# A change to a kernel

A Trainium2 kernel in Tile. Each change is traced through the code before it is run; then its result is given, and at the end why.

## The inputs

From the reference program:

~~~python
D_MODEL = 1024
BATCH = 1
SEQ = 256
DEPTH = 1
D_MIX = D_MODEL
D_MLSTM = D_MIX // 2
D_DIFF = D_MIX - D_MLSTM
ML_HEADS = 4
ML_HD = D_MLSTM // ML_HEADS
CONV_W = 4
CHUNK = 128
DA_HEADS = 4
DA_VD = D_DIFF // DA_HEADS
DA_QD = DA_VD // 2
Q_BLOCK = 128
REL_BUCKETS = 32
REL_MAX_DIST = 128
N_GROUPS = 4
EXP_PER_GROUP = 8
N_EXPERTS = N_GROUPS * EXP_PER_GROUP
TOP_K_FINE = 2
D_FF_EXP = 512
EPS = 1e-6
SUBLN_EPS = 1e-5
IN_COLS = 3 * D_MLSTM + 3 * D_DIFF
kernel_name = 'hybrid_mlstm_diffattn_hmoe'
_drawn_inputs = setup_inputs
def setup_inputs(seed: int = 0) -> dict:
    key = jax.random.key(seed)
    ks = jax.random.split(key, 32)
    f32 = jnp.float32
    def nrm(k, shape, sc):
        return jax.random.normal(k, shape, f32) * sc
    L = DEPTH
    b_i = nrm(ks[7], (L, ML_HEADS), 0.1)
    b_f = jnp.linspace(3.0, 6.0, ML_HEADS, dtype=f32)[None, :] + nrm(ks[8], (L, ML_HEADS), 0.01)
    return {
        'x': nrm(ks[0], (BATCH, SEQ, D_MODEL), 1.0),
        'w_in': nrm(ks[1], (L, D_MODEL, IN_COLS), D_MODEL ** -0.5),
        'conv_w': nrm(ks[2], (L, CONV_W, D_MLSTM), CONV_W ** -0.5),
        'conv_b': nrm(ks[3], (L, D_MLSTM), 0.01),
        'w_mq': nrm(ks[4], (L, ML_HEADS, ML_HD, ML_HD), ML_HD ** -0.5),
        'w_mk': nrm(ks[5], (L, ML_HEADS, ML_HD, ML_HD), ML_HD ** -0.5),
        'w_mgate': nrm(ks[6], (L, 3 * D_MLSTM, 2 * ML_HEADS), 0.1 * (3 * D_MLSTM) ** -0.5),
        'b_mgate': jnp.concatenate([b_i, b_f], axis=-1),
        'm_norm_g': 1.0 + nrm(ks[9], (L, D_MLSTM), 0.02),
        'm_skip': 1.0 + nrm(ks[10], (L, D_MLSTM), 0.02),
        'lambda_qk': nrm(ks[11], (L, 4, DA_QD), 0.1),
        'da_norm_g': 1.0 + nrm(ks[12], (L, DA_VD), 0.02),
        'rel_bias': nrm(ks[13], (REL_BUCKETS, DA_HEADS), 0.2),
        'w_out': nrm(ks[14], (L, D_MIX, D_MODEL), D_MIX ** -0.5),
        'norm1_g': 1.0 + nrm(ks[15], (L, D_MODEL), 0.02),
        'norm2_g': 1.0 + nrm(ks[16], (L, D_MODEL), 0.02),
        'w_rg': nrm(ks[17], (L, D_MODEL, N_GROUPS), D_MODEL ** -0.5),
        'b_rg': nrm(ks[18], (L, N_GROUPS), 0.01),
        'w_re': nrm(ks[19], (L, D_MODEL, N_GROUPS, EXP_PER_GROUP), D_MODEL ** -0.5),
        'b_re': nrm(ks[20], (L, N_GROUPS, EXP_PER_GROUP), 0.01),
        'w_eg': nrm(ks[21], (L, N_EXPERTS, D_MODEL, D_FF_EXP), D_MODEL ** -0.5),
        'w_eu': nrm(ks[22], (L, N_EXPERTS, D_MODEL, D_FF_EXP), D_MODEL ** -0.5),
        'w_ed': nrm(ks[23], (L, N_EXPERTS, D_FF_EXP, D_MODEL), D_FF_EXP ** -0.5),
        'normf_g': 1.0 + nrm(ks[24], (D_MODEL,), 0.02),
    }
def setup_inputs(seed=0):
    import zlib
    import numpy as np
    out = dict(_drawn_inputs(seed))
    spreads = {}
    factors = {'conv_b': 3.477,
     'm_norm_g': 13.716,
     'm_skip': 27.27,
     'da_norm_g': 11.427,
     'b_rg': 15.374,
     'b_re': 20.548,
     'normf_g': 8.111,
     'norm2_g': 5.242}
    for name, (base, spread) in spreads.items():
        noise = np.random.default_rng([zlib.crc32(name.encode()), seed]).standard_normal(out[name].shape)
        drawn = base * np.exp(spread * noise) if base else spread * noise
        out[name] = __import__('jax').numpy.asarray(drawn.astype(out[name].dtype))
    for name, factor in factors.items():
        out[name] = (out[name] * factor).astype(out[name].dtype)
    return out
~~~

## The kernel

This version passes the check below. Parts that the changes do not touch are left out, as marked.

~~~python
import math
from contextlib import ExitStack
import numpy as np
import concourse.bass as bass
import concourse.tile as tile
from concourse import mybir
from concourse._compat import with_exitstack
F32 = mybir.dt.float32
BF16 = mybir.dt.bfloat16
F32R = mybir.dt.float32r
I32 = mybir.dt.int32
U32 = mybir.dt.uint32
AF = mybir.ActivationFunctionType
OP = mybir.AluOpType
AX = mybir.AxisListType
P = 128
S = 256
NT = 2
D = 1024
KD = 8
H = 4
NE = 32
NR = 36
NG = 4
EPG = 8
FF = 512
CAP = 64
NEG = -1.0e30
BIG = 1.0e4
EPS = 1e-6
SUB_EPS = 1e-5
LAM_INIT = 0.2
SET_EXP_LN = "natural_log_exp_and_others"
NWA, NWB, NWZ = 6, 11, 4
NPJ = 4
NST = 4
NWARM, NW1, NW2, NW3 = 11, 4, 14, 4
NL = 3
A_ID, A_COL, A_N = 0, 128, 128 + 45
R_CW, R_CB, R_MN, R_MS, R_DA, R_N1, R_N2 = 0, 16, 20, 24, 28, 29, 37
B_TRI, B_ONE, B_IO, B_IG, B_WR, B_RB, B_N2, B_NF, B_N = 0, 128, 256, 320, 352, 640, 676, 684, 812
M_WQ, M_WK, M_WG, M_SEL, M_BG, M_BKT, M_REL, M_LAM, M_MASK, M_N = 0, 512, 1024, 1408, 1444, 1445, 1829, 1833, 2089, 2345
def packed(i):
# ... lines 44 to 53 left out
    b[:, B_ONE:B_ONE + P] = 1.0
    b[:, B_IO:B_IO + CAP] = np.arange(CAP)
    b[:, B_IG:B_IG + NE] = np.arange(NE) // EPG
    wr = b[:, B_WR:B_WR + KD * NR].reshape(P, KD, NR)
    wr[:, :, :NG] = i["w_rg"].reshape(KD, P, NG).transpose(1, 0, 2)
    wr[:, :, NG:] = i["w_re"].reshape(KD, P, NE).transpose(1, 0, 2)
    b[:, B_RB:B_RB + NG] = i["b_rg"].reshape(1, NG)
    b[:, B_RB + NG:B_RB + NR] = i["b_re"].reshape(1, NE)
    b[:, B_N2:B_N2 + KD] = i["norm2_g"].reshape(P, KD)
    b[:KD, B_NF:B_NF + P] = i["normf_g"].reshape(KD, P)
    m = np.zeros((P, M_N), np.float32)
    m[:, M_MASK:M_MASK + P] = np.where(p[:, None] <= p[None, :], 0.0, NEG)
# ... lines 66 to 68 left out
    for j in range(8):
        m[j::32, M_SEL + (j if j < 4 else 28 + j)] = 1.0
    m[0:4, M_BG], m[32:36, M_BG] = i["b_mgate"].reshape(8)[0:4], i["b_mgate"].reshape(8)[4:8]
    n = 255 - np.arange(384)
# ... lines 73 to 76 left out
    for j in range(384):
        m[bkt[j] if n[j] >= 0 else 32, M_BKT + j] = 8.0 if n[j] >= 0 else NEG
    m[:32, M_REL:M_REL + H] = i["rel_bias"]
    m[32, M_REL:M_REL + H] = 1.0
    m[:, M_LAM:M_LAM + 256] = i["lambda_qk"].reshape(1, 256)
    return {"pack_a": a, "pack_b": b, "pack_m": m}
@with_exitstack
def kernel_body(ctx: ExitStack, tc: tile.TileContext,
                       x, w_in, w_out, w_eg, w_eu, w_ed, pack_a, pack_b, pack_m, out, dbg=None):
    nc = tc.nc
    V, A, G, T, SY = nc.vector, nc.scalar, nc.gpsimd, nc.tensor, nc.sync
    PS = bass.MemoryType.PSUM
    def dap(t, off, ap):
        return bass.AP(tensor=t.tensor, offset=t.offset + off, ap=ap)
    cp = ctx.enter_context(tc.tile_pool(name="cp", bufs=1, side="left"))
    wa = ctx.enter_context(tc.tile_pool(name="wa", bufs=NWA, side="left"))
    dr = ctx.enter_context(tc.tile_pool(name="dr", bufs=1, space=bass.MemoryType.DRAM))
    bx = ExitStack()
    p1, p2, p3, p4 = (bx.enter_context(tc.tile_pool(name=f"p{i}", bufs=1, side="left")) for i in range(1, 5))
    bj, bz = ExitStack(), ExitStack()
    psj = bj.enter_context(tc.tile_pool(name="psj", bufs=1, space=PS, side="left"))
    pz = bz.enter_context(tc.tile_pool(name="pz", bufs=1, side="right"))
    py = bz.enter_context(tc.tile_pool(name="py", bufs=1, side="right"))
    ps = bz.enter_context(tc.tile_pool(name="ps", bufs=1, space=PS, side="right"))
    A.preload_act_table_set(SET_EXP_LN)
    warm = cp.tile([P, P], BF16, name="warm")
    V.memset(warm, 0.0)
    ca = cp.tile([P, A_N], F32, name="ca")
    cb = cp.tile([P, B_N], F32, name="cb")
    cm = p1.tile([P, M_MASK], F32, name="cm")
    mask = p2.tile([P, S], F32, name="mask")
    xs = p4.tile([P, NT, D], F32, name="xs")
# ... lines 109 to 114 left out
    def col(i):
        return ca[:, A_COL + i:A_COL + i + 1]
    def pj():
        return psj.tile([P, 512], F32, name="pj", tag="pj", bufs=NPJ)
    def pm():
        return ps.tile([P, 512], F32, name="pm", tag="pm", bufs=8 - NPJ)
    def t4(shape, dt=F32, name="t4"):
        return p1.tile(shape, dt, name=name, tag="t4", bufs=2)
    behind = [None]
    def rstd_of(ss, n, scale, eps):
        v = cp.tile([P, n], F32, name="rs_v", tag="rs_v", bufs=4)
        r = cp.tile([P, n], F32, name="rs_r", tag="rs_r", bufs=4)
        y = cp.tile([P, n], F32, name="rs_y", tag="rs_y", bufs=4)
        o = cp.tile([P, n], F32, name="rs_o", tag="rs_o", bufs=6)
        V.tensor_scalar(v, ss, scale, eps, op0=OP.mult, op1=OP.add)
        A.activation(r, v, AF.Ln)
        behind[0] = A.activation(r, r, AF.Exp, scale=-0.5)
        V.scalar_tensor_tensor(y, r, -1.0, r, op0=OP.mult, op1=OP.mult)
        V.tensor_scalar(r, r, 0.5, None, op0=OP.mult)
        V.tensor_tensor(y, y, v, op=OP.mult)
        V.scalar_tensor_tensor(o, y, 3.0, r, op0=OP.add, op1=OP.mult)
        return o
    def row_of(c, pool, name):
        p_ = pm()
        for t in range(NT):
            T.matmul(p_[:, t * P:(t + 1) * P], c[:, t:t + 1].to_broadcast([P, P]), ident, start=True, stop=True)
        r = pool.tile([P, S], F32, name=name)
        V.tensor_copy(r, p_[:, :S])
        return r
    def w_half():
        return wa.tile([P, 4, 512], F32, name="w", tag="w")
    def keep_warm(n, pw, after=None):
        wide = warm[:, None, :].to_broadcast([P, 4, P])
        for _ in range(n):
            if after is None:
                T.matmul(pw, warm, wide, start=True, stop=True)
            else:
                with tc.issue_after(after.ins):
                    after = T.matmul(pw, warm, wide, start=True, stop=True)
    keep_warm(NWARM, pm())
    NIN = 3 * D
    blocks = {}
    def load_block(c0, pieces=1):
        hs = []
        for hf in range(2):
            w = w_half()
            n = 4 // pieces
            for i in range(pieces):
                SY.dma_start(w[:, i * n:(i + 1) * n],
                             dap(w_in, (4 * hf + i * n) * P * NIN + c0, [[NIN, P], [P * NIN, n], [1, 512]]))
            hs.append(w)
        blocks[c0] = hs
    load_block(0, 2)
    SY.dma_start(cm, pack_m[:, :M_MASK])
# ... lines 169 to 171 left out
    hH = p3.tile([P, KD, S], F32R, name="hH")
    hL = p3.tile([P, KD, S], F32R, name="hL")
    ss1 = p4.tile([P, NT], F32, name="ss1")
    def split(raw):
        wh = pz.tile([P, 512], F32R, name="wh", tag="wh", bufs=NST)
        wl = pz.tile([P, 512], F32R, name="wl", tag="wl", bufs=NST)
        with tc.high_priority():
            A.activation(wh, raw, AF.Copy)
            V.tensor_tensor(wl, raw, wh.bitcast(F32), op=OP.subtract)
        return wh, wl
    def x_T(k2):
        pt = pm()
        for t in range(NT):
            for j in range(2):
                k = 2 * k2 + j
                T.transpose(pt[:, j * S + t * P:j * S + (t + 1) * P], xs[:, t, k * P:(k + 1) * P], ident)
        for j in range(2):
            k = 2 * k2 + j
            A.activation(hH[:, k], pt[:, j * S:(j + 1) * S], AF.Copy, scale=col(R_N1 + k))
            V.scalar_tensor_tensor(hL[:, k], pt[:, j * S:(j + 1) * S], col(R_N1 + k), hH[:, k].bitcast(F32),
                                   op0=OP.mult, op1=OP.subtract)
    def proj_T(c0):
        o = [pj() for _ in range(2)]
        for k2 in range(4):
            if c0 == 0:
                x_T(k2)
            for k in (2 * k2, 2 * k2 + 1):
                wh, wl = split(blocks[c0][k // 4][:, k % 4])
                for m in range(4):
                    om = o[m // 2][:, (m % 2) * S:(m % 2 + 1) * S]
                    cs = slice(m * P, (m + 1) * P)
                    T.matmul(om, wh[:, cs], hH[:, k], start=(k == 0 and m % 2 == 0), stop=False,
                             skip_group_check=True)
                    T.matmul(om, wh[:, cs], hL[:, k], start=False, stop=False, skip_group_check=True)
                    T.matmul(om, wl[:, cs], hH[:, k], start=False, stop=(k == KD - 1), skip_group_check=True)
        return [o[m // 2][:, (m % 2) * S:(m % 2 + 1) * S] for m in range(4)]
    def proj_tok(c0):
        o = [pj() for _ in range(NT)]
        for k in range(KD):
            wh, wl = split(blocks[c0][k // 4][:, k % 4])
            for t in range(NT):
                ts = slice(t * P, (t + 1) * P)
                T.matmul(o[t], hH[:, k, ts], wh, start=(k == 0), stop=False)
                T.matmul(o[t], hL[:, k, ts], wh, start=False, stop=False)
                T.matmul(o[t], hH[:, k, ts], wl, start=False, stop=(k == KD - 1))
        return o
    cpad = t4([P, H, S + 3], name="cpad")
    V.memset(cpad[:, :, 0:3], 0.0)
    cT = py.tile([P, H, S], F32, name="cT", tag="cT")
    o = proj_T(0)
    load_block(1536)
    for t in range(NT):
        A.activation(t4([P, D], name="sq"), xs[:, t], AF.Square, accum_out=ss1[:, t:t + 1])
    r1 = rstd_of(ss1, NT, 1.0 / D, EPS)
    R1 = row_of(r1, py, "R1")
    with tc.high_priority():
        pt = pm()
        T.matmul(pt[:H, :384], cm[:33, M_REL:M_REL + H], cm[:33, M_BKT:M_BKT + 384], start=True, stop=True)
        brow = p1.tile([H, 384], F32, name="brow")
        V.tensor_copy(brow, pt[:H, :384])
        bdr = dr.tile([H, P, 384], F32, name="bdr")
        SY.dma_start(bdr, brow[:, None, :].to_broadcast([H, P, 384]))
        bt = p2.tile([P, H, S], F32, name="bt")
# ... lines 235 to 242 left out
    for h2 in range(2):
        hs = slice(2 * h2, 2 * h2 + 2)
        A.activation(sg[:, hs], cT[:, hs], AF.Exp, scale=-1.0)
        A.activation(sg[:, hs], sg[:, hs], AF.Ln, bias=1.0)
# ... lines 247 to 249 left out
    ld = p4.tile([P, 2], F32, name="ld")
    lp = p1.tile([P, 2, 64], F32, name="lp")
# ... lines 252 to 254 left out
    nlam = p4.tile([P, 1], F32, name="nlam")
    V.tensor_tensor(nlam, ld[:, 1:2], ld[:, 0:1], op=OP.subtract)
    V.tensor_scalar(nlam, nlam, -LAM_INIT, None, op0=OP.add)
    va = p2.tile([P, NT, H, P + 1], F32, name="va")
# ... lines 259 to 263 left out
    qk = p2.tile([P, H, 2, S], F32, name="qk")
    qT, kT = qk[:, :, 0], qk[:, :, 1]
    for h in range(H):
        pq = pm()
        T.matmul(pq[:, :S], cm[:, M_WQ + h * P:M_WQ + (h + 1) * P], cT[:, h], start=True, stop=True)
        T.matmul(pq[:, S:], cm[:, M_WK + h * P:M_WK + (h + 1) * P], cT[:, h], start=True, stop=True)
        (V.tensor_copy if h % 2 else A.copy)(qk[:, h], pq.rearrange("p (i s) -> p i s", i=2))
    vT = t4([P, H, S], name="vT")
    for h2 in range(2):
# ... lines 273 to 283 left out
    gp = p1.tile([P, S], F32, name="gp")
# ... lines 285 to 287 left out
    def gt(name):
        return p1.tile([4, S], F32, name=name)
    gi, gf, ga, bb, mm = (gt(n) for n in ("gi", "gf", "ga", "bb", "mm"))
    lf, ones_r = ga, one[:4, 0:1].to_broadcast([4, S])
    nm = p2.tile([4, S], F32, name="nm")
# ... lines 293 to 295 left out
    A.activation(ga, ga, AF.Exp, scale=-1.0)
    A.activation(ga, ga, AF.Ln, bias=1.0)
    V.scalar_tensor_tensor(lf, gf, 0.0, ga, op0=OP.min, op1=OP.subtract)
    aa = p1.tile([4, 2, S], F32, name="aa")
# ... lines 300 to 308 left out
    ac = p4.tile([P, 2, NT, H], F32, name="ac")
    V.tensor_copy(ac, pt[:, :16].rearrange("p (i t h) -> p i t h", i=2, t=NT))
    enm = p4.tile([P, NT, H], F32, name="enm")
    A.activation(enm, ac[:, 1], AF.Exp, scale=-1.0)
    qdT = p2.tile([P, H, S], F32, name="qdT")
    kdT = p2.tile([P, H, S], F32, name="kdT")
    o = proj_T(1536)
    load_block(2560)
    for h in range(H):
        V.tensor_tensor(qdT[:, h], o[h], R1, op=OP.mult)
    o = proj_T(2048)
    load_block(1024)
    for h in range(H):
        V.tensor_tensor(kdT[:, h], o[h], R1, op=OP.mult)
    vd = p3.tile([P, NT, 512], F32, name="vd")
    o = proj_tok(2560)
    wo = []
    for j in range(2):
        for kk in (1, 0):
            w = w_half()
            SY.dma_start(w, dap(w_out, kk * 4 * P * D + j * 512, [[D, P], [P * D, 4], [1, 512]]))
            wo.append(w)
    for t in range(NT):
        A.activation(vd[:, t], o[t], AF.Copy, scale=r1[:, t:t + 1])
    hn = py.tile([P, NT, H, P + 1], F32, name="hn", tag="hn")
    st6 = p4.tile([P, H, NT, 6], F32, name="st6")
    mv = p4.tile([P, H, NT, 2], F32, name="mv")
    r_h = p4.tile([P, H, NT], F32, name="r_h")
    v_h = p4.tile([P, H, NT], F32, name="v_h")
    Es = []
    for h in range(H):
        pM = pm()
        T.matmul(pM[:, :S], ident[:4, h:h + 1].to_broadcast([4, P]), nm, start=True, stop=True)
        E = p2.tile([P, S + P], F32, name="E", tag="E", bufs=H)
        V.scalar_tensor_tensor(E[:, :S], pM[:, :S], ac[:, 0, 0, h:h + 1], mask, op0=OP.add, op1=OP.add)
        V.scalar_tensor_tensor(E[:, S:], pM[:, P:S], ac[:, 0, 1, h:h + 1], mask[:, :P], op0=OP.add, op1=OP.add)
        A.activation(E, E, AF.Exp)
        Es.append(E)
    yH = pz.tile([P, KD, S], F32R, name="yH")
    yL = pz.tile([P, KD, S], F32R, name="yL")
    tq = (slice(0, P), slice(P, P + S))
    mx = p4.tile([P, H, 2, NT], F32, name="mx")
    sm_ = p4.tile([P, H, 2, NT], F32, name="sm_")
    sr = p4.tile([P, H, 2, NT], F32, name="sr")
    ls = []
    for h in range(H):
        l = p4.tile([P, 2, S + P], F32, name="l", tag="l", bufs=H)
        ls.append(l)
        pq = [pm(), pm()]
        for t in range(NT):
            for c in range(2):
                cs = slice(c * 64, (c + 1) * 64)
                T.matmul(pq[c][:, tq[t]], qdT[cs, h, t * P:(t + 1) * P], kdT[cs, h, :(t + 1) * P],
                         start=True, stop=True)
        for t in range(NT):
# ... lines 364 to 372 left out
        V.reciprocal(sr[:, h], sm_[:, h])
        V.scalar_tensor_tensor(sr[:, h, 1], sm_[:, h, 0], nlam, sr[:, h, 1], op0=OP.mult, op1=OP.mult)
        for t in range(NT):
            V.scalar_tensor_tensor(l[:, 0, tq[t]], l[:, 1, tq[t]], sr[:, h, 1, t:t + 1], l[:, 0, tq[t]],
                                   op0=OP.mult, op1=OP.add)
    sd = p4.tile([P, H, NT], F32, name="sd")
    pos = []
    for h in range(H):
        pT = pm()
        for i in range(3):
            T.transpose(pT[:, i * P:(i + 1) * P], ls[h][:, 0, i * P:(i + 1) * P], ident)
        aT = ls[h][:, 1]
        A.activation(aT, pT[:, :S + P], AF.Copy)
        if h % 2 == 0:
            po2_ = pm()
        po = po2_[:, (h % 2) * S:(h % 2 + 1) * S]
        pos.append(po)
        vs = slice(h * P, (h + 1) * P)
        T.matmul(po[:, :P], aT[:, :P], vd[:, 0, vs], start=True, stop=True)
        T.matmul(po[:, P:S], aT[:, P:S], vd[:, 0, vs], start=True, stop=False)
        T.matmul(po[:, P:S], aT[:, S:], vd[:, 1, vs], start=False, stop=True)
        for t in range(NT):
            A.activation(p4.tile([P, P], F32, name="sq2", tag="sq2", bufs=2), po[:, t * P:(t + 1) * P], AF.Square,
                         accum_out=sd[:, h, t:t + 1])
    yd = [None] * H
    for h2 in range(2):
        hs = slice(2 * h2, 2 * h2 + 2)
        V.tensor_tensor(sd[:, hs], sd[:, hs], sr[:, hs, 0], op=OP.mult)
        V.tensor_tensor(sd[:, hs], sd[:, hs], sr[:, hs, 0], op=OP.mult)
# ... lines 402 to 404 left out
        for h in (2 * h2, 2 * h2 + 1):
            yd[h] = ls[h][:, 0, :S]
            for t in range(NT):
                V.tensor_scalar(yd[h][:, t * P:(t + 1) * P], pos[h][:, t * P:(t + 1) * P],
                                r_d[:, 2 * (h % 2) + t:2 * (h % 2) + t + 1], 1.0 - LAM_INIT, op0=OP.mult, op1=OP.mult)
    for h2 in range(2):
        pt = pm()
        for h in (2 * h2, 2 * h2 + 1):
            q = (h % 2) * S
            for t in range(NT):
                T.transpose(pt[:, q + t * P:q + (t + 1) * P], yd[h][:, t * P:(t + 1) * P], ident)
        hs = slice(H + 2 * h2, H + 2 * h2 + 2)
        pt = pt.rearrange("p (h s) -> p h s", h=2)
        A.activation(yH[:, hs], pt, AF.Copy, scale=col(R_DA))
# ... lines 419 to 424 left out
    for h in range(H):
        W = Es[h]
        pv = pj()[:, :NT * (P + 1)].rearrange("p (t d) -> p t d", t=NT)
        T.matmul(pv[:, 0], W[:, :P], va[:, 0, h], start=True, stop=True)
        T.matmul(pv[:, 1], W[:, P:S], va[:, 0, h], start=True, stop=False)
        T.matmul(pv[:, 1], W[:, S:], va[:, 1, h], start=False, stop=True)
        (V.tensor_copy if h % 2 else A.copy)(hn[:, :, h], pv)
        for t in range(NT):
            V.bn_stats(st6[:, h, t], hn[:, t, h, :P])
# ... lines 434 to 440 left out
    s_h = rstd_of(v_h.rearrange("p h t -> p (h t)"), H * NT, 1.0, EPS).rearrange("p (h t) -> p h t", h=H)
    V.tensor_tensor(s_h, s_h, r_h, op=OP.mult)
    for h in range(H):
        for t in range(NT):
            V.tensor_scalar(hn[:, t, h, :P], hn[:, t, h, :P], mv[:, h, t, 0:1], s_h[:, h, t:t + 1],
                            op0=OP.subtract, op1=OP.mult)
    o = proj_T(1024)
    zs = py.tile([P, H, S], F32, name="zs", tag="zs")
    for h in range(H):
        V.tensor_tensor(zs[:, h], o[h], R1, op=OP.mult)
    for h2 in range(2):
        hs = slice(2 * h2, 2 * h2 + 2)
        A.activation(zs[:, hs], zs[:, hs], AF.Exp, scale=-1.0)
        A.activation(zs[:, hs], zs[:, hs], AF.Ln, bias=1.0)
        A.activation(zs[:, hs], zs[:, hs], AF.Exp, scale=-1.0)
    for h in range(H):
# ... lines 457 to 459 left out
        tm = py.tile([P, S], F32, name="tm", tag="tm", bufs=2)
# ... lines 461 to 466 left out
    pacc = ctx.enter_context(tc.tile_pool(name="pacc", bufs=1, space=PS, side="left", reuse_waits="tile"))
    acc = [[pacc.tile([P, 512], F32, name=f"acc{j}{t}") for t in range(NT)] for j in range(2)]
    for j in range(2):
        for t in range(NT):
            T.matmul(acc[j][t], ident, xs[:, t, j * 512:(j + 1) * 512], start=True, stop=False, skip_group_check=True)
    bx.close()
    wbs = [ctx.enter_context(tc.tile_pool(name=f"wb{i}", bufs=1, side="left", reuse_waits="tile"))
           for i in range(NWB)]
    xc = ctx.enter_context(tc.tile_pool(name="xc", bufs=1, side="left", reuse_waits="tile"))
    ss2 = cp.tile([P, NT, 2], F32, name="ss2")
    trib = cp.tile([P, P], BF16, name="trib")
    oneb = cp.tile([P, P], BF16, name="oneb")
    V.tensor_copy(trib, tri)
    V.memset(oneb, 1.0)
    x1 = [py.tile([P, NT, 512], F32, name="x1", tag=n) for n in ("cT", "zs")]
    x1c = xc.tile([P, NT, KD, P], F32, name="x1c")
    wr = cb[:, B_WR:B_WR + KD * NR].rearrange("p (k n) -> p k n", k=KD)
    wrg = py.tile([P, KD, NR], F32, name="wrg")
    V.tensor_tensor(wrg, wr, ca[:, A_COL + R_N2:A_COL + R_N2 + KD, None].to_broadcast([P, KD, NR]), op=OP.mult)
    pl, pw = pm(), pm()
    def keep_x1(j, after):
        with tc.issue_after(after.ins):
            for t in range(NT):
                A.copy(x1c[:, t, :, j * 64:(j + 1) * 64],
                       x1[j][:, t].rearrange("p (q k) -> p k q", k=KD))
    for j in range(2):
        js = slice(j * 512, (j + 1) * 512)
        po = acc[j]
        n = 0
        for kk in (1, 0):
            for k in range(4 * kk, 4 * kk + 4):
                wh, wl = split(wo[2 * j + 1 - kk][:, k % 4])
                for t in range(NT):
                    ts = slice(t * P, (t + 1) * P)
                    T.matmul(po[t], yH[:, k, ts], wh, start=False, stop=False, skip_group_check=True)
                    T.matmul(po[t], yL[:, k, ts], wh, start=False, stop=False, skip_group_check=True)
                    T.matmul(po[t], yH[:, k, ts], wl, start=False, stop=(n == KD - 1), skip_group_check=True)
                n += 1
        for t in range(NT):
            V.tensor_copy(x1[j][:, t], po[t])
        x1T = py.tile([P, 4, S], F32, name="x1T", tag="hn")
        for h2 in range(2):
# ... lines 509 to 521 left out
        for t in range(NT):
            A.activation(py.tile([P, 512], BF16, name="tm", tag="tm", bufs=2), po[t], AF.Square,
# ... lines 524 to 526 left out
        if j == 0:
            lg0 = cp.tile([P, NT, NR], F32, name="lg0")
# ... lines 529 to 534 left out
    def sm(name, n, dt=F32):
        return cp.tile([P, NT, n], dt, name=name)
# ... lines 537 to 560 left out
    oh2 = cp.tile([P, NT, 2, NE], F32, name="oh2")
# ... lines 562 to 566 left out
    T.matmul(pr_[:, :NE], trib, oh[:, 0], start=True, stop=True)
    T.matmul(pr_[:, NE:2 * NE], oneb, oh[:, 0], start=True, stop=False)
    pe = T.matmul(pr_[:, NE:2 * NE], trib, oh[:, 1], start=False, stop=True)
    keep_warm(NW3, pw, pe)
    rk = sm("rk", NE)
# ... lines 572 to 585 left out
    mp = ctx.enter_context(tc.tile_pool(name="mp", bufs=1, side="right", reuse_waits="tile"))
    psm = ctx.enter_context(tc.tile_pool(name="psm", bufs=4, space=PS, side="right", reuse_waits="tile"))
    def pmm():
        return psm.tile([P, 512], F32, name="pmm", tag="pmm", bufs=4)
    pgu = po2 = pmm
    wzs = [ctx.enter_context(tc.tile_pool(name=f"wz{i}", bufs=1, side="right", reuse_waits="tile"))
           for i in range(NWZ)]
    order = [wa] + wbs[:7] + [wa] + wbs[7:9] + [wa] + wbs[9:] + [wa] * 3 + wzs
    count = [0]
    def load_w(src, ee, hf, pieces):
        w = []
        for _ in ee:
            w.append(order[count[0] % len(order)].tile([P, 4, 512], F32, name="w", tag="w"))
            count[0] += 1
        w = [v.rearrange("p a b -> p (a b)") for v in w]
        n = 2048 // pieces
        for i in range(pieces):
            for v, e in zip(w, ee):
                SY.dma_start(v[:, i * n:(i + 1) * n], dap(src, e * D * FF + hf * 2048 + i * n, [[4096, P], [1, n]]))
        return w
    def slots(n, G_, Gw):
        pt = pmm()
        for t in range(NT):
            T.transpose(pt[:n, t * P:(t + 1) * P], G_[:, t], ident)
        for i, g in enumerate((G_, Gw)):
            for t in range(NT):
                T.matmul(pt[:n, S + i:S + i + 1], g[:, t], r2[:, t:t + 1], start=(t == 0), stop=(t == NT - 1))
        S_ = mp.tile([P, S], F32R, name="S_", tag="S_", bufs=2)
        rg = mp.tile([P, 2], F32, name="rg", tag="rg", bufs=2)
        V.tensor_copy(S_[:n], pt[:n, :S])
        V.tensor_copy(rg[:n], pt[:n, S:S + 2])
        return S_, rg[:, 1:2], rg[:, 0:1]
    def gather(n, G_):
        xg = mp.tile([P, KD, P], F32, name="xg", tag="xg", bufs=2)
        for k4 in range(2):
            px_ = pmm()
            for i in range(4):
                k = 4 * k4 + i
                for t in range(NT):
                    T.matmul(px_[:, i * P:i * P + n], x1c[:, t, k], G_[:, t], start=(t == 0), stop=(t == NT - 1))
            sc = cb[:, B_N2 + 4 * k4:B_N2 + 4 * k4 + 4, None]
            V.tensor_tensor(xg[:, 4 * k4:4 * k4 + 4, :n], px_.rearrange("p (k s) -> p k s", k=4)[:, :, :n],
                            sc.to_broadcast([P, 4, n]), op=OP.mult)
        return xg
    def hidden(n, sg_, pu_, gs):
        hid = mp.tile([P, 4, P], F32, name="hid", tag="hid", bufs=1)
        V.scalar_tensor_tensor(hid[:n], sg_[:n].rearrange("p (q k) -> p k q", k=4), gs[:n, :1],
                               pu_[:n].rearrange("p (q k) -> p k q", k=4), op0=OP.mult, op1=OP.mult)
        pt = pmm()
        for k in range(4):
            T.transpose(pt[:, k * P:k * P + n], hid[:n, k], ident[:n, :n])
        hT = mp.tile([P, 4, P], F32, name="hT", tag="hT", bufs=1)
        A.copy(hT[:, :, :n], pt.rearrange("p (k s) -> p k s", k=4)[:, :, :n])
        return hT
    def halves(n, oj):
        oH = mp.tile([P, 512], F32R, name="oH", tag="oH", bufs=1)
        oL = mp.tile([P, 512], F32R, name="oL", tag="oL", bufs=1)
        A.copy(oH[:n], oj[:n])
        V.tensor_tensor(oL[:n], oj[:n], oH[:n].bitcast(F32), op=OP.subtract)
        return oH, oL
    def scatter(n, S_, oj, j, stop=False):
        for o_ in halves(n, oj):
            for t in range(NT):
                T.matmul(acc[j][t], S_[:n, t * P:(t + 1) * P], o_[:n], start=False, stop=stop, skip_group_check=True)
    def one_hot(pr):
        es = slice(2 * pr, 2 * pr + 2)
        Gm = mp.tile([P, NT, 2, CAP], F32, name="Gm", tag="Gm", bufs=2)
        V.tensor_tensor(Gm, iota[:, None, None, :].to_broadcast([P, NT, 2, CAP]),
                        rk[:, :, es, None].to_broadcast([P, NT, 2, CAP]), op=OP.is_equal)
        return Gm
    def prep(pr):
        es = slice(2 * pr, 2 * pr + 2)
        Gm = one_hot(pr)
        Gw = mp.tile([P, NT, 2, CAP], F32, name="Gw", tag="Gw", bufs=1)
        Gv, Gwv = (g.rearrange("p t e c -> p t (e c)") for g in (Gm, Gw))
        xg = gather(P, Gv)
        V.tensor_tensor(Gw, Gm, wt[:, :, es, None].to_broadcast([P, NT, 2, CAP]), op=OP.mult)
        return xg, *slots(P, Gv, Gwv)
    def load(pr, pieces=1):
        ws = {}
        for n_, src in (("g", w_eg), ("u", w_eu), ("d", w_ed)):
            for hf in range(2):
                ws[n_, 0, hf], ws[n_, 1, hf] = load_w(src, (2 * pr, 2 * pr + 1), hf, pieces)
        return ws
    def up(ws, n_, xg):
        p_ = pgu()
        for k in range(KD):
            for i in range(2):
                k4 = k % 4
                T.matmul(p_[i * CAP:(i + 1) * CAP], xg[:, k, i * CAP:(i + 1) * CAP],
                         ws[n_, i, k // 4][:, k4 * FF:(k4 + 1) * FF], start=(k == 0), stop=(k == KD - 1))
        return p_
    def gate(ws, xg, rs):
        sg_ = mp.tile([P, FF], F32, name="sg_", tag="sg_", bufs=1)
        A.activation(sg_, up(ws, "g", xg), AF.Silu, scale=rs[:, :1])
        return sg_
    def down(ws, hT, ojs):
        for k in range(4):
            for i in range(2):
                for j in range(2):
                    c0 = (k % 2) * D + j * 512
                    T.matmul(ojs[j][i * CAP:(i + 1) * CAP], hT[:, k, i * CAP:(i + 1) * CAP],
                             ws["d", i, k // 2][:, c0:c0 + 512], start=(k == 0), stop=(k == 3))
        return ojs
    ext = mp.tile([P, NE], F32, name="ext")
    beg = mp.tile([P, NE], F32, name="beg")
    nov = mp.tile([P, 1], I32, name="nov")
    ctr = mp.tile([P, 1], F32, name="ctr")
    def for_the_end():
        pc = pmm()
        T.matmul(pc[:, :NE], oneb, oh[:, 0], start=True, stop=False)
        T.matmul(pc[:, :NE], oneb, oh[:, 1], start=False, stop=True)
        tmp = mp.tile([P, NE], F32, name="tmp")
        V.tensor_scalar(ext, pc[:, :NE], float(CAP), None, op0=OP.is_gt)
        for j in range(2, S // CAP):
            V.scalar_tensor_tensor(ext, pc[:, :NE], float(j * CAP), ext, op0=OP.is_gt, op1=OP.add)
        V.tensor_scalar(tmp, ext, 0.0, 1.0, op0=OP.mult, op1=OP.add)
        V.tensor_tensor_scan(beg, tmp, ext, initial=0.0, op0=OP.mult, op1=OP.add)
        V.tensor_copy(nov, beg[:, NE - 1:NE])
        V.tensor_tensor(beg, beg, ext, op=OP.subtract)
        V.memset(ctr, 0.0)
    LAST = NE // 2 - 1
    ws, pre = load(0), prep(0)
    for pr in range(LAST):
        xg, S_, gs, rs = pre
        if pr:
            pre = prep(pr + 1)
        sg_ = gate(ws, xg, rs)
        hT = hidden(P, sg_, up(ws, "u", xg), gs)
        if not pr:
            pre = prep(1)
        ws_n = load(pr + 1, 2 if pr + 1 == LAST else 1)
        for j, oj in enumerate(down(ws, hT, [po2(), po2()])):
            scatter(P, S_, oj, j)
        if pr == 1:
            for_the_end()
        ws = ws_n
    xg_l, S_l, gs_l, rs_l = pre
    sg_l = gate(ws, xg_l, rs_l)
    tc.keep_in_program_order(A.preload_act_table_set(SET_EXP_LN))
    n_ov = nc.values_load(nov[0:1, 0:1], min_val=0, max_val=2 * S // (CAP + 1))
    with tc.If(n_ov > 0):
        with tc.For_i(0, n_ov, 1):
            dl = mp.tile([P, NE], F32, name="dl")
            se = mp.tile([P, NE], F32, name="se")
# ... lines 731 to 734 left out
            jj = mp.tile([P, 2], F32, name="jj")
            ei = mp.tile([P, 1], I32, name="ei")
# ... lines 737 to 740 left out
            V.tensor_copy(ei, jj[:, 1:2])
            V.tensor_scalar(jj[:, 0:1], jj[:, 0:1], float(CAP), None, op0=OP.mult)
            cr = mp.tile([P, NT, 1], F32, name="cr")
            cw = mp.tile([P, NT, 1], F32, name="cw")
            bx_ = mp.tile([P, NT, NE], F32, name="bx_")
            seb = se[:, None, :].to_broadcast([P, NT, NE])
            V.tensor_tensor(bx_, rk, seb, op=OP.mult)
            V.tensor_reduce(cr, bx_, axis=AX.X, op=OP.add)
            V.tensor_scalar(cr, cr, jj[:, 0:1], None, op0=OP.subtract)
            V.tensor_tensor(bx_, wt, seb, op=OP.mult)
            V.tensor_reduce(cw, bx_, axis=AX.X, op=OP.add)
            eid = SY.value_load(ei[0:1, 0:1], min_val=0, max_val=NE - 1)
            wx = {}
            free_w = [order[(count[0] + n) % len(order)] for n in range(6)]
            for n_, src in (("g", w_eg), ("u", w_eu), ("d", w_ed)):
                v = src.rearrange("o e d f -> (o e) (d f)")[bass.ds(eid, 1)].rearrange("e (p n) -> (e p) n", p=P)
                for hf in range(2):
                    w = free_w.pop(0).tile([P, 4, 512], F32, name="w", tag="w")
                    wx[n_, hf] = w.rearrange("p a b -> p (a b)")
                    SY.dma_start(wx[n_, hf], v[:, hf * 2048:(hf + 1) * 2048])
            Gm = mp.tile([P, NT, 2, CAP], F32, name="Gm", tag="Gm", bufs=2)[:, :, 0]
            Gw = mp.tile([P, NT, 2, CAP], F32, name="Gw", tag="Gw", bufs=1)[:, :, 0]
            V.tensor_tensor(Gm, iota[:, None, :].to_broadcast([P, NT, CAP]), cr.to_broadcast([P, NT, CAP]), op=OP.is_equal)
            V.tensor_tensor(Gw, Gm, cw.to_broadcast([P, NT, CAP]), op=OP.mult)
            xg = gather(CAP, Gm)
            S_, gs, rs = slots(CAP, Gm, Gw)
            pg_, pu_ = pgu(), pgu()
            for n_, p_ in (("g", pg_), ("u", pu_)):
                for k in range(KD):
                    k4 = k % 4
                    T.matmul(p_[:CAP], xg[:, k, :CAP], wx[n_, k // 4][:, k4 * FF:(k4 + 1) * FF],
                             start=(k == 0), stop=(k == KD - 1))
            sg_ = mp.tile([P, 512], F32R, name="oL", tag="oL", bufs=1).bitcast(F32)
            nr = mp.tile([P, 1], F32, name="nr")
            V.tensor_scalar(nr[:CAP], rs[:CAP], -1.0, None, op0=OP.mult)
            A.activation(sg_[:CAP], pg_[:CAP], AF.Exp, scale=nr[:CAP, :1])
            A.activation(sg_[:CAP], sg_[:CAP], AF.Ln, bias=1.0)
            A.activation(sg_[:CAP], sg_[:CAP], AF.Exp, scale=-1.0)
            V.scalar_tensor_tensor(sg_[:CAP], pg_[:CAP], rs[:CAP, :1], sg_[:CAP], op0=OP.mult, op1=OP.mult)
            hT = hidden(CAP, sg_, pu_, gs)
            for j in range(2):
                oj = po2()
                for k in range(4):
                    c0 = (k % 2) * D + j * 512
                    T.matmul(oj[:CAP], hT[:, k, :CAP], wx["d", k // 2][:, c0:c0 + 512], start=(k == 0), stop=(k == 3))
                scatter(CAP, S_, oj, j)
    nfb = order[(count[0] + 6) % len(order)].tile([P, 4, 512], F32, name="w", tag="w").rearrange("p a b -> p (a b)")
    for j in range(2):
        p_ = pmm()
        for k in range(4):
            T.matmul(p_[:, k * P:(k + 1) * P], ident[:KD, 4 * j + k:4 * j + k + 1].to_broadcast([KD, P]),
                     cb[:KD, B_NF:B_NF + P], start=True, stop=True)
        A.copy(nfb[:, j * 512:(j + 1) * 512], p_)
    hT = hidden(P, sg_l, up(ws, "u", xg_l), gs_l)
    ssf = mp.tile([P, 2, NT], F32, name="ssf")
    zt = [mp.tile([P, D], F32, name="xg", tag="xg", bufs=2) for _ in range(NT)]
    for j, oj in enumerate(down(ws, hT, [pgu(), pgu()])):
        js = slice(j * 512, (j + 1) * 512)
        scatter(P, S_l, oj, j, True)
        for t in range(NT):
            A.activation(mp.tile([P, FF], F32, name="sg_", tag="sg_", bufs=1), acc[j][t], AF.Square,
                         accum_out=ssf[:, j, t:t + 1])
            V.tensor_tensor(zt[t][:, js], acc[j][t], nfb[:, js], op=OP.mult)
            if j:
                V.tensor_tensor(ssf[:, 0, t:t + 1], ssf[:, 0, t:t + 1], ssf[:, 1, t:t + 1], op=OP.add)
                rf = rstd_of(ssf[:, 0, t:t + 1], 1, 1.0 / D, EPS)
                V.tensor_scalar(zt[t][:, :512], zt[t][:, :512], rf, None, op0=OP.mult)
                A.activation(zt[t][:, 512:], zt[t][:, 512:], AF.Copy, scale=rf)
                for i, E in enumerate((SY, A)):
                    E.dma_start(dap(out, t * P * D + i * 512, [[D, P], [1, 512]]), zt[t][:, i * 512:(i + 1) * 512])
_BIG = ["x", "w_in", "w_out", "w_eg", "w_eu", "w_ed"]
_OUTS = [((1, 256, 1024), 'float32')]
def laid_out(inputs):
    i = {n: np.ascontiguousarray(a) for n, a in inputs.items()}
    return {**{n: i[n] for n in _BIG}, **packed(i)}
def kernel(**inputs):
    import concourse.bacc as _bacc
    from concourse.bass_utils import run_bass_kernel_spmd as _run
    nc = _bacc.Bacc("TRN2", target_bir_lowering=False, num_devices=1)
    arrays, args = {}, []
    for name, a in laid_out(inputs).items():
        arrays[f"in_{name}_dram"] = a
        args.append(nc.dram_tensor(f"in_{name}_dram", a.shape, mybir.dt.from_np(a.dtype), kind="ExternalInput").ap())
    for i, (shape, dtype) in enumerate(_OUTS):
        args.append(nc.dram_tensor(f"out_{i}_dram", shape, mybir.dt.from_np(np.dtype(dtype)),
                                   kind="ExternalOutput").ap())
    with tile.TileContext(nc, schedule_with_timeline_sim=True) as tc:
        kernel_body(tc, *args)
    r = _run(nc, [arrays], core_ids=[0])
    return r.results[0]["out_0_dram"]
~~~

## The check

Each version is built for the chip and then run in the instruction-level simulator with its race detector on. The run must end, and the outputs must be finite and agree with the reference within bounds. A version can fail by a data race, a semaphore race, a deadlock, NaN or inf, wrong values, a read of memory that it has not written, or a refusal by the build. The simulator fills memory that was never written with NaN and refuses most reads of bytes that still belong to an earlier tile. Tile gives a tile its slot at its first write; tiles of one tag take their slots in the order in which the code first writes them, while other ready work may be reordered; a deadlock over slots is found when the kernel is built. The race detector takes semaphore waits and drains, with what follows from them, as order. Queue order serves between TensorE's matmuls and transposes, except in the row-tile case below; on another engine it does not order a compute instruction's write after an earlier compute instruction's read, whatever the distance. It also counts as data races, when nothing orders them, two engines on one PSUM bank and 32-partition quadrant, reads included; two matmuls from different row tiles of one tiling mode into one bank and quadrant; and two Pool instructions in which different Q7 cores both read or both write the same 16 partitions, the cores being counted from each operand's start partition. A wait on an engine's compute instruction covers its earlier compute instructions. Most reads of SBUF or PSUM bytes last written under another tensor's name are refused, padding included.

## Change 1, to the kernel above

~~~diff
--- before.py
+++ after.py
@@ -1,5 +1,5 @@
 import math
-from contextlib import ExitStack
+from contextlib import ExitStack, nullcontext
 import numpy as np
 import concourse.bass as bass
 import concourse.tile as tile
@@ -31,7 +31,7 @@
 SUB_EPS = 1e-5
 LAM_INIT = 0.2
 SET_EXP_LN = "natural_log_exp_and_others"
-NWA, NWB, NWZ = 6, 11, 4
+NWA, NWB, NWZ = 6, 11, 5
 NPJ = 4
 NST = 4
 NWARM, NW1, NW2, NW3 = 11, 4, 14, 4
@@ -190,20 +190,21 @@
             A.activation(hH[:, k], pt[:, j * S:(j + 1) * S], AF.Copy, scale=col(R_N1 + k))
             V.scalar_tensor_tensor(hL[:, k], pt[:, j * S:(j + 1) * S], col(R_N1 + k), hH[:, k].bitcast(F32),
                                    op0=OP.mult, op1=OP.subtract)
-    def proj_T(c0):
+    def proj_T(c0, behind={}):
         o = [pj() for _ in range(2)]
         for k2 in range(4):
             if c0 == 0:
                 x_T(k2)
             for k in (2 * k2, 2 * k2 + 1):
                 wh, wl = split(blocks[c0][k // 4][:, k % 4])
-                for m in range(4):
-                    om = o[m // 2][:, (m % 2) * S:(m % 2 + 1) * S]
-                    cs = slice(m * P, (m + 1) * P)
-                    T.matmul(om, wh[:, cs], hH[:, k], start=(k == 0 and m % 2 == 0), stop=False,
-                             skip_group_check=True)
-                    T.matmul(om, wh[:, cs], hL[:, k], start=False, stop=False, skip_group_check=True)
-                    T.matmul(om, wl[:, cs], hH[:, k], start=False, stop=(k == KD - 1), skip_group_check=True)
+                with tc.issue_after(behind[k].ins) if k in behind else nullcontext():
+                    for m in range(4):
+                        om = o[m // 2][:, (m % 2) * S:(m % 2 + 1) * S]
+                        cs = slice(m * P, (m + 1) * P)
+                        T.matmul(om, wh[:, cs], hH[:, k], start=(k == 0 and m % 2 == 0), stop=False,
+                                 skip_group_check=True)
+                        T.matmul(om, wh[:, cs], hL[:, k], start=False, stop=False, skip_group_check=True)
+                        T.matmul(om, wl[:, cs], hH[:, k], start=False, stop=(k == KD - 1), skip_group_check=True)
         return [o[m // 2][:, (m % 2) * S:(m % 2 + 1) * S] for m in range(4)]
     def proj_tok(c0):
         o = [pj() for _ in range(NT)]
@@ -376,7 +377,7 @@
             V.scalar_tensor_tensor(l[:, 0, tq[t]], l[:, 1, tq[t]], sr[:, h, 1, t:t + 1], l[:, 0, tq[t]],
                                    op0=OP.mult, op1=OP.add)
     sd = p4.tile([P, H, NT], F32, name="sd")
-    pos = []
+    pos, po_ends = [], []
     for h in range(H):
         pT = pm()
         for i in range(3):
@@ -390,7 +391,7 @@
         vs = slice(h * P, (h + 1) * P)
         T.matmul(po[:, :P], aT[:, :P], vd[:, 0, vs], start=True, stop=True)
         T.matmul(po[:, P:S], aT[:, P:S], vd[:, 0, vs], start=True, stop=False)
-        T.matmul(po[:, P:S], aT[:, S:], vd[:, 1, vs], start=False, stop=True)
+        po_ends.append(T.matmul(po[:, P:S], aT[:, S:], vd[:, 1, vs], start=False, stop=True))
         for t in range(NT):
             A.activation(p4.tile([P, P], F32, name="sq2", tag="sq2", bufs=2), po[:, t * P:(t + 1) * P], AF.Square,
                          accum_out=sd[:, h, t:t + 1])
@@ -444,7 +445,7 @@
         for t in range(NT):
             V.tensor_scalar(hn[:, t, h, :P], hn[:, t, h, :P], mv[:, h, t, 0:1], s_h[:, h, t:t + 1],
                             op0=OP.subtract, op1=OP.mult)
-    o = proj_T(1024)
+    o = proj_T(1024, {2: po_ends[0], 4: po_ends[1], 5: po_ends[2], 6: po_ends[3]})
     zs = py.tile([P, H, S], F32, name="zs", tag="zs")
     for h in range(H):
         V.tensor_tensor(zs[:, h], o[h], R1, op=OP.mult)
@@ -615,8 +616,9 @@
         V.tensor_copy(S_[:n], pt[:n, :S])
         V.tensor_copy(rg[:n], pt[:n, S:S + 2])
         return S_, rg[:, 1:2], rg[:, 0:1]
-    def gather(n, G_):
-        xg = mp.tile([P, KD, P], F32, name="xg", tag="xg", bufs=2)
+    def gather(n, G_, xg=None):
+        if xg is None:
+            xg = mp.tile([P, KD, P], F32, name="xg", tag="xg", bufs=1)
         for k4 in range(2):
             px_ = pmm()
             for i in range(4):
@@ -627,8 +629,11 @@
             V.tensor_tensor(xg[:, 4 * k4:4 * k4 + 4, :n], px_.rearrange("p (k s) -> p k s", k=4)[:, :, :n],
                             sc.to_broadcast([P, 4, n]), op=OP.mult)
         return xg
+    def free(i):
+        w = order[(count[0] + i) % len(order)].tile([P, 4, 512], F32, name="w", tag="w")
+        return w.rearrange("p a b -> p (a b)")
     def hidden(n, sg_, pu_, gs):
-        hid = mp.tile([P, 4, P], F32, name="hid", tag="hid", bufs=1)
+        hid = mp.tile([P, 512], F32R, name="oH", tag="oH", bufs=1).bitcast(F32).rearrange("p (k s) -> p k s", k=4)
         V.scalar_tensor_tensor(hid[:n], sg_[:n].rearrange("p (q k) -> p k q", k=4), gs[:n, :1],
                                pu_[:n].rearrange("p (q k) -> p k q", k=4), op0=OP.mult, op1=OP.mult)
         pt = pmm()
@@ -675,8 +680,9 @@
                 T.matmul(p_[i * CAP:(i + 1) * CAP], xg[:, k, i * CAP:(i + 1) * CAP],
                          ws[n_, i, k // 4][:, k4 * FF:(k4 + 1) * FF], start=(k == 0), stop=(k == KD - 1))
         return p_
-    def gate(ws, xg, rs):
-        sg_ = mp.tile([P, FF], F32, name="sg_", tag="sg_", bufs=1)
+    def gate(ws, xg, rs, sg_=None):
+        if sg_ is None:
+            sg_ = mp.tile([P, FF], F32R, name="oL", tag="oL", bufs=1).bitcast(F32)
         A.activation(sg_, up(ws, "g", xg), AF.Silu, scale=rs[:, :1])
         return sg_
     def down(ws, hT, ojs):
@@ -721,7 +727,7 @@
             for_the_end()
         ws = ws_n
     xg_l, S_l, gs_l, rs_l = pre
-    sg_l = gate(ws, xg_l, rs_l)
+    sg_l = gate(ws, xg_l, rs_l, free(8)[:, :FF])
     tc.keep_in_program_order(A.preload_act_table_set(SET_EXP_LN))
     n_ov = nc.values_load(nov[0:1, 0:1], min_val=0, max_val=2 * S // (CAP + 1))
     with tc.If(n_ov > 0):
@@ -751,18 +757,16 @@
             V.tensor_reduce(cw, bx_, axis=AX.X, op=OP.add)
             eid = SY.value_load(ei[0:1, 0:1], min_val=0, max_val=NE - 1)
             wx = {}
-            free_w = [order[(count[0] + n) % len(order)] for n in range(6)]
             for n_, src in (("g", w_eg), ("u", w_eu), ("d", w_ed)):
                 v = src.rearrange("o e d f -> (o e) (d f)")[bass.ds(eid, 1)].rearrange("e (p n) -> (e p) n", p=P)
                 for hf in range(2):
-                    w = free_w.pop(0).tile([P, 4, 512], F32, name="w", tag="w")
-                    wx[n_, hf] = w.rearrange("p a b -> p (a b)")
+                    wx[n_, hf] = free(len(wx))
                     SY.dma_start(wx[n_, hf], v[:, hf * 2048:(hf + 1) * 2048])
             Gm = mp.tile([P, NT, 2, CAP], F32, name="Gm", tag="Gm", bufs=2)[:, :, 0]
             Gw = mp.tile([P, NT, 2, CAP], F32, name="Gw", tag="Gw", bufs=1)[:, :, 0]
             V.tensor_tensor(Gm, iota[:, None, :].to_broadcast([P, NT, CAP]), cr.to_broadcast([P, NT, CAP]), op=OP.is_equal)
             V.tensor_tensor(Gw, Gm, cw.to_broadcast([P, NT, CAP]), op=OP.mult)
-            xg = gather(CAP, Gm)
+            xg = gather(CAP, Gm, free(9)[:, :KD * P].rearrange("p (k s) -> p k s", k=KD))
             S_, gs, rs = slots(CAP, Gm, Gw)
             pg_, pu_ = pgu(), pgu()
             for n_, p_ in (("g", pg_), ("u", pu_)):
@@ -784,7 +788,7 @@
                     c0 = (k % 2) * D + j * 512
                     T.matmul(oj[:CAP], hT[:, k, :CAP], wx["d", k // 2][:, c0:c0 + 512], start=(k == 0), stop=(k == 3))
                 scatter(CAP, S_, oj, j)
-    nfb = order[(count[0] + 6) % len(order)].tile([P, 4, 512], F32, name="w", tag="w").rearrange("p a b -> p (a b)")
+    nfb = free(6)
     for j in range(2):
         p_ = pmm()
         for k in range(4):
@@ -793,12 +797,13 @@
         A.copy(nfb[:, j * 512:(j + 1) * 512], p_)
     hT = hidden(P, sg_l, up(ws, "u", xg_l), gs_l)
     ssf = mp.tile([P, 2, NT], F32, name="ssf")
-    zt = [mp.tile([P, D], F32, name="xg", tag="xg", bufs=2) for _ in range(NT)]
+    zt = free(7)
+    zt = [zt[:, t * D:(t + 1) * D] for t in range(NT)]
     for j, oj in enumerate(down(ws, hT, [pgu(), pgu()])):
         js = slice(j * 512, (j + 1) * 512)
         scatter(P, S_l, oj, j, True)
         for t in range(NT):
-            A.activation(mp.tile([P, FF], F32, name="sg_", tag="sg_", bufs=1), acc[j][t], AF.Square,
+            A.activation(mp.tile([P, KD, P], F32, name="xg", tag="xg", bufs=1).rearrange("p k s -> p (k s)")[:, :FF], acc[j][t], AF.Square,
                          accum_out=ssf[:, j, t:t + 1])
             V.tensor_tensor(zt[t][:, js], acc[j][t], nfb[:, js], op=OP.mult)
             if j:
~~~

### Trace

1. The hunks in order.
 - Import `nullcontext`.
 - `NWZ` 4 to 5: one more 8 KiB right-side pool, and a longer `order`.
 - `proj_T(c0, behind={})`: PE-only edges around the matmuls of chosen k.
 - `po_ends` collects four matmuls, and `proj_T(1024, {2,4,5,6})` uses them.
 - `gather`: tag xg goes to bufs=1, with an optional destination.
 - `free(i)`: a tile from `order`.
 - `hidden`: hid moves into tag oH.
 - `gate`: sg_ moves into tag oL, or into a given AP.
 - `sg_l` goes to free(8). The overflow loop takes free(0..5) and free(9). nfb is free(6), zt is free(7), and the Square dumps go into tag xg.

2. Python scope. `behind` in `proj_T` is a parameter hiding the outer list that `rstd_of` closes over; `rstd_of` still sees the outer one, and the `{}` default is never mutated. `free(len(wx))` evaluates its right side before the key is stored, giving 0,1,2,3,4,5. `free` reads `count[0]` when called.

3. Space. Removed from mp: tag sg_ (512*4 = 2048 B), tag hid (4*128*4 = 2048 B), one xg buffer (8*128*4 = 4096 B), in all 8192 B per partition. Added: wz4 at 4*512*4 = 8192 B. The right side's total is unchanged to the byte.

4. Ring arithmetic. `order` is 1+7+1+2+1+2+3+5 = 22 long, with wa at indices 0, 8, 11, 14, 15, 16: six, equal to NWA. Loads are 16 pairs of 12, so count ends at 192 and 192 mod 22 = 16. The last load used counts 180..191, indices 4..15. Are ten free slots really free? Indices 16..21, 0..3 are free(0)..free(9): free(0)=wa, free(1..5)=wz0..4, free(6)=wa, free(7)=wbs0, free(8)=wbs1, free(9)=wbs2. None meets 4..15, and no two free(i) coincide. Ten of ten are used, with none over.

5. The steady ring. A tile at count c reuses the slot of c-22. For load(pr+1) that is counts 12pr-10 to 12pr+1: ten tiles of pair pr-1 and the first two of pair pr (gate weights, hf 0). Those two are read by `gate(ws, xg, rs)` of pr, written in the code before `load(pr+1)`. First trip: load(1), counts 12..23, reuses indices 0 and 1, held by pair 0's gate weights, after pair 0's gate. Last: load(15) likewise. Nothing in pair pr needs load(pr+1), so there is no cycle.

6. wa at the end. The latest six wa tiles are pair 14's 16 and 0 and pair 15's 8, 11, 14, 15. Pair 15's four stay live to the tail's `up` and `down`. The loop's free(0) and the later nfb take at most two more: the two of pair 14, released after its gate and down. The first-write order is loop tile, then nfb, as the code has it. Enough slots.

7. sg_l in wbs1. Index 2 last held count 178, a pair-14 down weight. `A.activation(sg_, up(ws, "g", xg), AF.Silu...)` must wait for pair 14's `down`, which stands earlier. Could the gate's pmm tile starve that down? Tag pmm's first writes follow code order, so down's two accumulators come first. Reads of sg_l are the 512 columns the Silu wrote. The overflow loop touches free(0..5) and free(9) only, so sg_l survives it.

8. xg at bufs=1 is the sharp change. For pr >= 1, `pre = prep(pr + 1)` stands before `gate` and `up(ws, "u", xg)` that read the old xg. Does this lock? Call the pmm tiles A, B (gather), C (slots), D (gate), E (up u). A's evacuation writes the new xg and must wait until D's and E's matmuls have read the old one. Four buffers: A and B stay full. C needs Gm and Gw from V, not the new xg, and is evacuated to S_ and rg, both with bufs=2, whose pair pr-1 holders end in scatter and hidden of pr-1. D is evacuated by Silu into oL. E then takes C's or D's buffer, from the free pool; E's matmuls end the old xg, and A and B drain.

9. Is V stuck behind the blocked xg write in step 8? The slot is given at the first write and other ready work may pass, so the Gw, S_ and rg writes on V go ahead, and the schedule comes out with the xg write after E's matmuls. At pr=0 `prep(1)` comes after `up` u, without the squeeze. At pr=14 prep(15) makes xg_l by the same path; middle trips repeat it.

10. xg_l stays live across the If. In the loop, `gather(CAP, Gm, free(9)...)` uses wbs2 and so asks nothing of tag xg. It writes `[:, 4*k4:4*k4+4, :64]` and the loop's matmuls read `xg[:, k, :CAP]`: written bytes only. After the If, the Square dumps take tag xg once xg_l's last reader, `up(ws, "u", xg_l)`, is done; that comes earlier. The dumps are never read.

11. Tags oL and oH. Pair sequence: sg_ (oL), hid (oH), then halves j=0 and j=1 (oH, oL each). sg_ dies at hidden's V product and hid at its transposes, both before any halves; the next sg_ waits for the scatter matmuls. In the overflow loop: sg_ as oL, hid as oH, then halves. The tail's hid follows. No two lifetimes of one tag must overlap. `hid` is written and read as F32 through the bitcast, so the transpose has F32 input, F32 `ident` and F32 PSUM. VectorE and ScalarE write SBUF here, which is legal.

12. zt. The two halves are columns 0..1023 and 1024..2047 of one tile. Every byte that the DMA reads is written first by the j=0 and j=1 products, then scaled. nfb is read in columns 0..1023, all written by two `A.copy`.

13. proj_T edges. po_ends[0..3] are traced before proj_T(1024), so the edges go forward only. Could a wh slot lock? z's split for k=6 needs a slot freed by k=2's matmuls, which follow po_ends[0]. po_ends need aT, vd, pm tiles; vd's own splits precede z's in tag order. z uses pj, not pm. No back path. The accumulation keeps its k order and `start` flags, with k=0 m even clearing the bank and m odd overwriting where bits are clear, which is how the Trainium skill's PSUM page describes `has_written`.

14. Forecast: a pass. The riskiest change is xg at bufs=1 under `prep(pr + 1)`; it closes because C and D drain without the new xg, leaving E a pmm buffer. What remains is a slot deadlock at build if that reordering or free choice of buffers were narrower than stated.

Verdict before the run: it passes the check (chance of passing: 83 in 100).

### Result

The version passed the check.

## Why change 1 passed

A near version deadlocked:

~~~text
DeadlockException: Deadlock detected!
Tile xg_4032 (needed by I-3972, BassTileConditionalBlock from kernel.py::728) is waiting for a slot of tag 'xg' (without tag= or offset=, a tile's tag is its name) of pool 'mp' (bufs=1); all of that tag's slots are held by xg_3790.
If the tiles on a line above must be live at the same time, raise bufs= for their tag or give some of them another tag.
  line 829, in kernel: with tile.TileContext(nc, schedule_with_timeline_sim=True) as tc:
~~~

From that version to this one (the hunks that bear on the fault; 3 others are left out):

~~~diff
--- before.py
+++ after.py
@@ -617,6 +617,7 @@
         V.tensor_copy(rg[:n], pt[:n, S:S + 2])
         return S_, rg[:, 1:2], rg[:, 0:1]
-    def gather(n, G_):
-        xg = mp.tile([P, KD, P], F32, name="xg", tag="xg", bufs=1)
+    def gather(n, G_, xg=None):
+        if xg is None:
+            xg = mp.tile([P, KD, P], F32, name="xg", tag="xg", bufs=1)
         for k4 in range(2):
             px_ = pmm()
@@ -629,4 +630,7 @@
                             sc.to_broadcast([P, 4, n]), op=OP.mult)
         return xg
+    def free(i):
+        w = order[(count[0] + i) % len(order)].tile([P, 4, 512], F32, name="w", tag="w")
+        return w.rearrange("p a b -> p (a b)")
     def hidden(n, sg_, pu_, gs):
         hid = mp.tile([P, 512], F32R, name="oH", tag="oH", bufs=1).bitcast(F32).rearrange("p (k s) -> p k s", k=4)
@@ -677,6 +681,7 @@
                          ws[n_, i, k // 4][:, k4 * FF:(k4 + 1) * FF], start=(k == 0), stop=(k == KD - 1))
         return p_
-    def gate(ws, xg, rs):
-        sg_ = mp.tile([P, FF], F32R, name="oL", tag="oL", bufs=1).bitcast(F32)
+    def gate(ws, xg, rs, sg_=None):
+        if sg_ is None:
+            sg_ = mp.tile([P, FF], F32R, name="oL", tag="oL", bufs=1).bitcast(F32)
         A.activation(sg_, up(ws, "g", xg), AF.Silu, scale=rs[:, :1])
         return sg_
@@ -723,5 +728,5 @@
         ws = ws_n
     xg_l, S_l, gs_l, rs_l = pre
-    sg_l = gate(ws, xg_l, rs_l)
+    sg_l = gate(ws, xg_l, rs_l, free(8)[:, :FF])
     tc.keep_in_program_order(A.preload_act_table_set(SET_EXP_LN))
     n_ov = nc.values_load(nov[0:1, 0:1], min_val=0, max_val=2 * S // (CAP + 1))
@@ -764,5 +767,5 @@
             V.tensor_tensor(Gm, iota[:, None, :].to_broadcast([P, NT, CAP]), cr.to_broadcast([P, NT, CAP]), op=OP.is_equal)
             V.tensor_tensor(Gw, Gm, cw.to_broadcast([P, NT, CAP]), op=OP.mult)
-            xg = gather(CAP, Gm)
+            xg = gather(CAP, Gm, free(9)[:, :KD * P].rearrange("p (k s) -> p k s", k=KD))
             S_, gs, rs = slots(CAP, Gm, Gw)
             pg_, pu_ = pgu(), pgu()
~~~

The easiest place to break was the `If` block: `xg_l` is written by `prep(15)` before it and last read after it by `hidden(P, sg_l, up(ws, "u", xg_l), gs_l)`, while tag `xg` now has `bufs=1`. This version keeps the loop off that tag with `gather(CAP, Gm, free(9)[:, :KD * P]...)`, where `gather` allocates only `if xg is None`.

The near version called `gather(CAP, Gm)`, so the loop asked for a second `xg` tile. The message says the `BassTileConditionalBlock` waits for a slot of tag `xg` (bufs=1), held by `xg_3790`, likely `xg_l`. The block is scheduled as one unit, and the reader behind it first writes a `pmm` tile, which in tag order comes after the `pmm` tiles first written inside the block, so it could not run first to release the slot.

The deciding rule, from the message and the code: tiles live at the same time across the block need separate slots. The kernel before the change had `bufs=2`, a spare buffer for the loop.

`sg_l` had the same shape of fault in the near version: it sat in tag `oL` (bufs=1), which the loop's `sg_` and `halves` also take. That second deadlock is not named by the message and not run; `free(8)[:, :FF]` removes it. Slots 16..21 and 0..3 are free of pair 15's weights at 4..15, so `free(8)` and `free(9)` hold nothing live.

On a chip. No chip run of this version is shown, and a pass in the simulator leaves that open.

The trace in hindsight. The forecast was right. Step 10 decided it: the loop's gather "asks nothing of tag xg" while `xg_l` is live. Step 7 does the same for `sg_l`, and step 4 shows that `free(8)` and `free(9)` are indices 2 and 3, outside 4..15. The recount agrees: 22 entries, 192 mod 22 = 16, last load at 4..15, 8192 bytes removed and added. The pass settles the doubt of steps 8, 9 and 14, that `prep(pr + 1)` could lock at the build with one `xg` buffer and four `pmm` buffers. Step 9's reordering was inferred from the stated scheduling rule. No step leaned on left-out lines for its verdict.

To carry over. When a tag is cut to one buffer or two tags are merged, list the tiles written before a conditional block and read after it, and check that the block allocates from their tags only where a tag has buffers to spare for the block's tiles.
